# A change to a kernel

A Trainium2 kernel in raw Bass. Each change is traced through the code before it is run; then its result is given, and at the end why.

## The inputs

From the reference program:

~~~python
D_MODEL = 1024
BATCH = 1
SEQ = 256
DEPTH = 1
HEAD_DIM = 64
BLOCK = 128
DIL_PATTERNS = ((128, 1), (512, 4), (2048, 16))
N_DIL_GROUPS = 3
DIL_HEADS_PER_GROUP = 8
DIL_HEADS = N_DIL_GROUPS * DIL_HEADS_PER_GROUP
DIL_WIDTH = DIL_HEADS * HEAD_DIM
DIL_MERGED = DIL_HEADS_PER_GROUP * HEAD_DIM
SWA_WINDOW = 128
SWA_Q_HEADS = 16
SWA_KV_HEADS = 2
SWA_Q_WIDTH = SWA_Q_HEADS * HEAD_DIM
SWA_KV_WIDTH = SWA_KV_HEADS * HEAD_DIM
IN_WIDTHS = (DIL_WIDTH, DIL_WIDTH, DIL_WIDTH, SWA_Q_WIDTH, SWA_KV_WIDTH, SWA_KV_WIDTH, D_MODEL, D_MODEL)
IN_WIDTH = sum(IN_WIDTHS)
MOE_GROUPS = 4
EXPERTS_PER_GROUP = 8
N_EXPERTS = MOE_GROUPS * EXPERTS_PER_GROUP
TOP_K = 2
D_EXPERT = 512
RMS_EPS = 1e-6
DEPTH_2 = 2
N_EVEN = (DEPTH_2 + 1) // 2
N_ODD = DEPTH_2 // 2
POOL_DIM = D_MODEL // 2
POOL_WINDOWS = (2, 4, 8, 16)
N_POOL_GROUPS = len(POOL_WINDOWS)
POOL_GROUP_DIM = POOL_DIM // N_POOL_GROUPS
MLA_HEADS = 8
QK_NOPE_DIM = 64
QK_ROPE_DIM = 32
QK_DIM = QK_NOPE_DIM + QK_ROPE_DIM
def setup_inputs(seed=0):
    out = dict(first_inputs(seed))
    for name, value in second_inputs(seed + 1).items():
        if name != "x":
            out[name + "_2"] = value
    return out
def setup_inputs(seed=0):
    import zlib
    import numpy as np
    out = dict(_drawn_inputs(seed))
    spreads = {}
    factors = {'b_group': 5.099,
     'b_router': 3.162,
     'ev_norm_2': 4.15,
     'ev_pool_scale_2': 4.615,
     'ev_q_norm_2': 8.0,
     'ev_kv_norm_2': 8.0,
     'od_norm_2': 6.097,
     'od_b_rgate_2': 8.0,
     'od_b_igate_2': 8.0,
     'xa_norm_x_2': 8.0,
     'xa_norm_mem_2': 8.0,
     'ffn_norm_2': 3.079,
     'final_norm_2': 2.782}
    for name, (base, spread) in spreads.items():
        noise = np.random.default_rng([zlib.crc32(name.encode()), seed]).standard_normal(out[name].shape)
        drawn = base * np.exp(spread * noise) if base else spread * noise
        out[name] = __import__('jax').numpy.asarray(drawn.astype(out[name].dtype))
    for name, factor in factors.items():
        out[name] = (out[name] * factor).astype(out[name].dtype)
    return out
~~~

## The kernel

This version passes the check below. Parts that the changes do not touch are left out, as marked.

~~~python
# ... lines 1 to 4 stand in the diff
F32 = mybir.dt.float32
F32R = mybir.dt.float32r
I32 = mybir.dt.int32
ALU = mybir.AluOpType
ACT = mybir.ActivationFunctionType
AX = mybir.AxisListType
P = 128
T = 256
D = 1024
DC = D // P
HD = 64
GROUPS = ((128, 1), (512, 4), (2048, 16))
DIL_HEADS = 8
# ... lines 18 to 23 left out
SLOTS = 64
TWICE = (PAIRS_OUT - 1) // P
# ... lines 26 to 31 left out
MLA_H, NOPE, ROPE, QK = 8, 64, 32, 96
XA_H, XA_HD = 4, 256
# ... lines 34 to 37 left out
HL = 3
UNIT = 2048
# ... lines 40 to 47 left out
def shape_constants():
# ... lines 49 to 56 left out
    first = np.concatenate([*pats, np.eye(P),
                            np.broadcast_to(np.arange(N_GRP, 0, -1), (P, N_GRP)),
                            np.broadcast_to(np.arange(N_EXP, 0, -1), (P, N_EXP))], 1).astype(np.float32)
# ... lines 60 to 72 left out
    second = np.concatenate([causal, swap, put.reshape(P, -1), freq,
# ... lines 74 to 80 left out
def build(nc, t, out):
    with ExitStack() as ctx:
        def sb(name, shape, dt=F32):
            return ctx.enter_context(nc.sbuf_tensor(name, shape, dt))
        def sem(name):
            return ctx.enter_context(nc.semaphore(name))
# ... lines 87 to 91 left out
        whi = [sb(f"whi{i}", [P, UNIT], F32R) for i in range(HL)]
        wlo = [sb(f"wlo{i}", [P, UNIT], F32R) for i in range(HL)]
        xh = sb("xh", [P, DC, T], F32R)
        xl = sb("xl", [P, DC, T], F32R)
# ... lines 96 to 105 left out
        ps = ctx.enter_context(nc.psum_tensor("ps", [P, 8, 512], F32))
        pat = c1[:, 0:1024].rearrange("p (g k) -> p g k", g=4)
        ident = c1[:, 1024:1152]
# ... lines 109 to 128 left out
        qs = chunks(36 * T, 8)
        ks, vs = chunks(44 * T, 1), area(45 * T, 2, P)
        sg = chunks(46 * T, 16)
        lg, logits = area(54 * T, 2, 36), area(55 * T, T)
        route = area(50 * T, PAIRS_OUT + P + N_EXP + 1)
        row_no, before = route[:, 0:PAIRS_OUT], route[:, PAIRS_OUT:PAIRS_OUT + P]
# ... lines 135 to 152 left out
        both = area(58 * T + 960, SLOTS)
# ... lines 154 to 187 left out
        raw_landed = [sem(f"raw_landed{i}") for i in range(RAW)]
        hi_ready, lo_ready, unit_used = sem("hi_ready"), sem("lo_ready"), sem("unit_used")
        lin_evac = [sem("lin_evac0"), sem("lin_evac1")]
        x_landed = [sem(f"x_landed{b}") for b in range(4)]
        consts_landed, second_landed = sem("consts_landed"), sem("second_landed")
        vec_landed, out_landed, x_again = sem("vec_landed"), sem("out_landed"), sem("x_again")
        ones_set = sem("ones_set")
        first_landed = [sem(f"first_landed{q}") for q in range(4)]
        first_hi, first_lo = sem("first_hi"), sem("first_lo")
        sq_ready, ss_ready, ms_ready, rstd_ready = sem("sq_ready"), sem("ss_ready"), sem("ms_ready"), sem("rstd_ready")
        h_ready, xh_ready, xl_ready = sem("h_ready"), sem("xh_ready"), sem("xl_ready")
        dve_step = sem("dve_step")
        silu_done, hid_ready, ah_ready, al_ready = (sem("silu_done"), sem("hid_ready"),
# ... lines 201 to 206 stand in the diff
        route_grp, route_grp_exp, route_two, route_two_exp = sems("route_grp route_grp_exp route_two route_two_exp")
        ranks_go, ranks_mm, logits_turned, route_landed, moe_starts = sems(
            "ranks_go ranks_mm logits_turned route_landed moe_starts")
# ... lines 210 to 213 left out
        store_go = sem("store_go")
        r_silu, r_hid, r_hid_mm, r_hid_h, r_hid_l, r_y, y_stored, y_scaled, y_summed, y_turned = sems(
            "r_silu r_hid r_hid_mm r_hid_h r_hid_l r_y y_stored y_scaled y_summed y_turned")
        y_landed = [sem(f"y_landed{a}") for a in range(4)]
        x_summed, sums_there = sem("x_summed"), sem("sums_there")
# ... lines 219 to 229 left out
        pool_step = sem("pool_step")
        mem_again = sem("mem_again")
        lam_abs, lam_exp, lam_scale, lru_half, lru_r, lru_i, lru_x, lru_a, lru_kept, lru_t, lru_t_max, lru_root = sems(
            "lam_abs lam_exp lam_scale lru_half lru_r lru_i lru_x lru_a lru_kept lru_t lru_t_max lru_root")
        result = sem("result")
        units = []
        def kview(w):
            return w.rearrange("(k p) n -> p k n", p=P)
        def cut(w, kc, step, n=None):
# ... lines 239 to 245 left out
        u_in = cut(t["w_in"][0], DC, 256)
# ... lines 247 to 291 left out
        for w in ("od_w_rgate_2", "od_w_igate_2"):
            units.append((t[w][0].rearrange("h (k p) n -> p (h k) n", p=P), DC, 256))
# ... lines 294 to 297 left out
        trio0 = [0, ffn[0][1]]
        def wview(buf, u, kc, n):
            return buf[u % HL][:, 0:kc * n].rearrange("p (k n) -> p k n", k=kc)
# ... lines 301 to 308 stand in the diff
        def attention(kind, l=0):
# ... lines 310 to 318 stand in the diff
                            c = 4 * g + hh // 2
                            sc.append([(qd[lo:lo + HD, c, qt * P:qt * P + P], kd[lo:lo + HD, c, 0:nk])])
                            bi.append((g, float(sl[8 * g + hh]) * 8.0))
# ... lines 322 to 328 stand in the diff
                for c in range(8):
                    for qt in range(2):
                        nk = P * (qt + 1)
                        sc, bi, pv = [], [], []
                        for i in range(2):
                            h = 2 * c + i
                            kv = h // 8
                            kk = ks[:, 0, :] if kv == i else kswap[:, 0, :]
                            sc.append([(qs[HD * i:HD * i + HD, c, qt * P:qt * P + P], kk[HD * i:HD * i + HD, 0:nk])])
# ... lines 338 to 344 stand in the diff
                        nk = P * (qt + 1)
                        sc, pv = [], []
                        for i in range(2):
                            h = 2 * c + i
# ... lines 349 to 355 stand in the diff
                        sc = [[(xq[:, 2 * h + k, qt * P:qt * P + P], xk[:, 2 * h + k, :]) for k in range(2)]]
# ... lines 357 to 363 stand in the diff
        mem_sq, x_sq = chunks(8 * T, 8), chunks(24 * T, 8)
        ev_h = over("ev_h", 8 * T, [P, DC, T], F32R)
        ev_l = over("ev_l", 16 * T, [P, DC, T], F32R)
        first_rstd = area(42 * T, T)
        cosr, sinr, turns, spare = area(43 * T, T), area(44 * T, T), area(41 * T, T), area(42 * T, T)
# ... lines 369 to 371 left out
        mq, my = chunks(54 * T, 8), chunks(29 * T, 4)
        xq, xk = chunks(8 * T, 8), chunks(0, 8)
        xv = area(16 * T, 2, 1024)
        lgate, lxb, lxc = chunks(8 * T, 8), area(16 * T, 8, T + 4), chunks(25 * T, 8)
        lr, li, lrc = chunks(33 * T, 8), chunks(41 * T, 8), chunks(54 * T, 8)
# ... lines 377 to 383 stand in the diff
        lat, kv_scaled, kv_rstd, q_rstd = hbuf[:, 3:6, :], hbuf[:, 6:7, :], hbuf[:, 7, :], scr[:, 2048:2304]
        sil = [scr[:, 0:512], scr[:, 512:1024]]
        hid = [scr[:, 1024:1536], scr[:, 1536:2048]]
        lc_h, lc_l = over("lc_h", 41 * T, [P, 4, T], F32R), over("lc_l", 45 * T, [P, 4, T], F32R)
        og_h, og_l = over("og_h", 54 * T, [P, DC, T], F32R), over("og_l", 25 * T, [P, DC, T], F32R)
        def lru_in(part, h, k):
            return part[:, 2 * (h % 2) + k, :]
# ... lines 391 to 395 left out
        def _(sp):
# ... lines 397 to 399 left out
            def load(u, src, i=None, step=6):
# ... lines 401 to 404 left out
                kc, n = src.shape[1], src.shape[2]
# ... lines 406 to 412 left out
            def load_gated(p0, n, g, uu, d):
# ... lines 414 to 425 left out
                    load(p0 + 3 * n - 2, d(n // 2 - 1, 0))
                    load(p0 + 3 * n - 1, d(n // 2 - 1, 1))
                else:
# ... lines 429 to 435 stand in the diff
            def rows_of(m):
                return P if m < HEAVY else SLOTS if m < FEW else SLOTS // 2
# ... lines 438 to 511 left out
                sp.wait_ge(result, b + 1)
                sp.dma_start(out.rearrange("(c p) t -> p c t", p=P)[:, 2 * b:2 * b + 2, :],
                             hbuf[:, 2 * b:2 * b + 2, :]).then_inc(out_landed, 16)
# ... lines 515 to 521 stand in the diff
                pe.wait_ge(lo_ready, (0 if i is None else i * step) + u + 1)
            def weights_in(u, i=None, step=6):
                high_in(u, i, step)
                low_in(u, i, step)
            def high_first(o, blocks, u, i=None):
                fresh, st["fresh"] = st["fresh"], False
                high_in(u, i)
                for b, parts in enumerate(blocks):
                    for a, (wh, wl, h, l) in enumerate(parts):
# ... lines 531 to 541 left out
            def triple(o, parts, first=True, last=True, group=True):
                fresh, st["fresh"] = st["fresh"], False
                mm = None
                for a, (wh, wl, h, l) in enumerate(parts):
                    if fresh and a % 2 == 0:
                        split_in()
                    mm = nc.tensor.matmul(o, wh, h, start=first and a == 0, stop=False, skip_group_check=not group)
                    nc.tensor.matmul(o, wh, l, start=False, stop=False, skip_group_check=not group)
                    mm = nc.tensor.matmul(o, wl, h, start=False, stop=last and a == len(parts) - 1,
                                          skip_group_check=not group)
                return mm
            def lin_bank():
                m = st["lin"]
                st["lin"] += 1
                if m >= 2:
                    pe.wait_ge(lin_evac[m % 2], m // 2)
                return ps[:, 6 + m % 2, :].rearrange("p (c t) -> p c t", c=2)
            def feature_unit(u, hsrc=None, lsrc=None, half=None, bank=None):
                hsrc, lsrc = hsrc or xh, lsrc or xl
                _, kc, n = units[u]
                if half != 1:
                    if bank is None:
                        st["bank"] = lin_bank()
                    else:
                        st["bank"] = ps[:, bank, :].rearrange("p (c t) -> p c t", c=2)
                o = st["bank"]
                wh, wl = wview(whi, u, kc, n), wview(wlo, u, kc, n)
                if half is None:
                    widths = [min(P, n - at) for at in range(0, n, P)]
                    blocks = [[(wh[:, k, b * P:b * P + w], wl[:, k, b * P:b * P + w], hsrc[:, k, :], lsrc[:, k, :])
                               for k in range(kc)] for b, w in enumerate(widths)]
                    high_first([o[0:w, b, :] for b, w in enumerate(widths)], blocks, u).then_inc(unit_used, 1)
                    return
                if half == 0:
                    weights_in(u)
                w = min(P, n - half * P)
# ... lines 578 to 583 stand in the diff
                if not part:
                    st["bank"] = lin_bank()
                    high_in(u)
                o = st["bank"]
                wh, wl = wview(whi, u, kc, n), wview(wlo, u, kc, n)
                fresh, st["fresh"] = st["fresh"], False
                both = [(tt, k) for tt in range(2) for k in range(kc)]
                steps = [(p, tt, k) for p in range(2) for tt, k in both]
                if part is not None:
                    steps = steps[part * len(steps) // parts:(part + 1) * len(steps) // parts]
# ... lines 594 to 608 left out
            def squares(k, c, at=0, bank=5, both=False, col=0):
                st["sq"] += 1
                pe.wait_ge(sq_ready, st["sq"])
# ... lines 612 to 625 left out
            def opening(o, u, h, l, both=False, bank=5):
                kc, n = (units[u][1], units[u][2]) if units[u] else (DC, T)
                weights_in(u)
                wh, wl = wview(whi, u, kc, n), wview(wlo, u, kc, n)
# ... lines 630 to 655 left out
            def split_in():
                st["xl"] += 1
                pe.wait_ge(xl_ready, st["xl"])
            def all_out():
                for b in range(2):
                    pe.wait_ge(lin_evac[b], (st["lin"] + 1 - b) // 2)
            def score(s, step):
                if s >= 1:
                    pe.wait_ge(att_biased, s)
                for g, pairs in enumerate(step["scores"]):
                    o = score_bank(step, g)
# ... lines 667 to 672 stand in the diff
                    pe.wait_ge(att_pt, s)
                b = 0
                for g in range(len(step["scores"])):
                    for kt in range(step["nk"] // P):
                        mm = nc.tensor.transpose(ps[:, 2 + b // 4, (b % 4) * P:(b % 4) * P + P],
                                                 S[s % 3][:, g, kt * P:kt * P + P], ident)
                        b += 1
                mm.then_inc(att_turned, 1)
            def mix(s, step, PT):
                y = st["y"]
                pe.wait_ge(att_pt, s + 1)
                if y >= 2:
                    pe.wait_ge(att_out, y - 1)
                per = step["nk"] // P
# ... lines 687 to 709 stand in the diff
            def gated(p0, n, trio):
                def gu(u, j, jj, i=None):
                    for w, bank in ((u, 4 + (2 * j) % 4), (u + 1, 5 + (2 * j) % 4)):
# ... lines 713 to 717 left out
                        wh, wl = wview(whi, w, DC, T), wview(wlo, w, DC, T)
# ... lines 719 to 722 left out
                def down(u, j, jj, i=None, first=False, last=False):
                    high_in(u, i)
                    pe.wait_ge(al_ready, jj)
                    wh, wl = wview(whi, u, 2, D), wview(wlo, u, 2, D)
# ... lines 727 to 757 left out
            def experts(p0):
# ... lines 759 to 767 left out
                def unit(u, m, up, part, i=None):
                    add = 0 if i is None else i * LOOP
                    high_in(u, i, 6 * LOOP)
                    wh, wl = wview(whi, u, 4, 512), wview(wlo, u, 4, 512)
                    four = slice(4 * part, 4 * part + 4)
                    rows = {}
                    for s in passes(m):
# ... lines 775 to 785 left out
                        for k in range(4):
                            nc.tensor.matmul(o, h[:, k, :], wh[:, k, :], start=part == 0 and k == 0, stop=False)
# ... lines 788 to 790 left out
                    for s in passes(m):
                        for k in range(4):
                            mm = nc.tensor.matmul(ps[:, s % 2 + 2 * up, :], rows[s][0][:, k, :], wl[:, k, :], start=False,
                                                  stop=part == 1 and k == 3)
# ... lines 795 to 800 stand in the diff
                    if m >= HEAVY:
                        pe.wait_ge(pair_out, add + m - HEAVY + 1)
                        pe.wait_ge(r_hid, add + first)
# ... lines 804 to 810 stand in the diff
                    if first >= 1:
                        pe.wait_ge(r_hid_l, add + first)
                    if 1 <= m <= TWICE:
                        pe.wait_ge(r_y, first)
# ... lines 815 to 821 stand in the diff
                    first, last = passes(m)[0], passes(m)[-1]
                    wh, wl = wview(whi, u, 2, D), wview(wlo, u, 2, D)
                    w = P if m < HEAVY else SLOTS
# ... lines 825 to 838 left out
                    if half == 1:
                        rows_by(hid_l, wh)
                        low_in(u, i, 6 * LOOP)
                        rows_by(hid_h, wl, stop=True).then_inc(unit_used, 1)
# ... lines 843 to 858 left out
                pe.wait_ge(xh_ready, st["xl"])
                for c in range(4):
                    gather(c, False)
                pe.wait_ge(xl_ready, st["xl"])
# ... lines 863 to 890 left out
            wh, wl = wview(whi, 0, DC, 256), wview(wlo, 0, DC, 256)
# ... lines 892 to 919 left out
            wh, wl = wview(whi, u, DC, 256), wview(wlo, u, DC, 256)
            triple(o[:, 0, :], [(wh[:, k, 0:P], wl[:, k, 0:P], xh[:, k, :], xl[:, k, :]) for k in range(DC)])
            for tt in range(2):
                for k in range(DC):
# ... lines 924 to 927 left out
                    mm = nc.tensor.matmul(oo, h, wl[:, k, P:256], start=False, stop=k == DC - 1)
            mm.then_inc(unit_used, 1)
            all_out()
            pe.wait_ge(consts_landed, 48)
            nc.tensor.matmul(ps[0:HD, 5, 0:T], ident[:, HD:P], ks[:, 0, :], start=True, stop=True)
            nc.tensor.matmul(ps[HD:P, 5, 0:T], ident[:, 0:HD], ks[:, 0, :], start=True,
# ... lines 934 to 941 stand in the diff
                feature_unit(u, ah, al)
                if u == u_br[0]:
                    st["fresh"] = True
                feature_unit(u + 1)
            st["fresh"] = True
            residual(u_out)
            opening(lin_bank(), u_router, xb_h, xb_l)
# ... lines 949 to 1016 left out
            wh, wl = wview(whi, u_qup, 2, 768), wview(wlo, u_qup, 2, 768)
# ... lines 1018 to 1038 left out
            wh, wl = wview(whi, u_kvup, 1, 1024), wview(wlo, u_kvup, 1, 1024)
# ... lines 1040 to 1055 left out
            wh, wl = wview(whi, u_pool, 4, P), wview(wlo, u_pool, 4, P)
# ... lines 1057 to 1088 left out
            for a in range(2):
                u = u_rg + a
                weights_in(u)
                wh, wl = wview(whi, u, DC, 256), wview(wlo, u, DC, 256)
# ... lines 1093 to 1114 left out
        def _(act):
            st = dict(hi=0, lin=0, step=0, split=0, want=0, norm=0, sums=0, top=moe)
            def hi(u, i=None, step=6):
# ... lines 1118 to 1122 left out
                nc.scalar.activation(whi[u % HL][:, 0:n], raw[u % RAW][:, 0:n], ACT.Copy).then_inc(hi_ready, 1)
# ... lines 1124 to 1176 left out
            def stage(us, tokens=None):
                for a, u in enumerate(us):
                    ahead(u)
                    m = st["lin"]
                    if tokens and m % 2 == 0:
                        act.wait_ge(col_there, 1)
                        act.wait_ge(unit_used, u + 1)
                        for tt in range(2):
                            last = nc.scalar.activation(tokens(a)[:, tt, :], ps[:, 6, tt * T:(tt + 1) * T], ACT.Copy,
                                                        scale=rcol[:, tt:tt + 1])
                        last.then_inc(lin_evac[0], 1)
                    st["lin"] += 1
            def exps(s, step):
                act.wait_ge(att_max, s + 1)
                b, nk = s % 3, step["nk"]
# ... lines 1192 to 1197 left out
                if step["merged"]:
                    last = nc.scalar.activation(S[b][:, 0:n, 0:nk], S[b][:, 0:n, 0:nk], ACT.Exp,
                                                bias=sm[:, b, 3:4], scale=step["scale"], accum_out=sm[:, b, 6:7])
                else:
                    for g in range(n):
                        last = nc.scalar.activation(S[b][:, g, 0:nk], S[b][:, g, 0:nk], ACT.Exp,
                                                    bias=sm[:, b, 3 + g:4 + g], scale=step["scale"],
                                                    accum_out=sm[:, b, 6 + g:7 + g])
# ... lines 1206 to 1218 stand in the diff
                base = st["step"]
                exps(base, steps[0])
                for a, step in enumerate(steps):
                    if a + 1 < len(steps):
                        exps(base + a + 1, steps[a + 1])
                    copy_turned(base + a, step, PT)
# ... lines 1225 to 1227 left out
            def experts(p0):
# ... lines 1229 to 1244 left out
                def up_out(u, s, i=None):
                    act.wait_ge(unit_used, (0 if i is None else i * (6 * LOOP)) + u)
                    nc.scalar.activation(hid[s % 2], ps[:, 2 + s % 2, :], ACT.Copy).then_inc(pair_out, 1)
# ... lines 1248 to 1357 left out
            def y_scale(tt):
                act.wait_ge(y_landed[2 * tt], 16)
                first = y_back[:, 2 * tt, :]
                nc.scalar.activation(first, first, ACT.Copy, scale=gates[:, tt, 0:1]).then_inc(y_scaled, 1)
            def gated(p0, n, trio):
# ... lines 1363 to 1365 left out
                def high(j, ready, used=None, i=None):
# ... lines 1367 to 1369 left out
                    nc.scalar.activation(ah[:, 2 * (j % 2):2 * (j % 2) + 2, :],
                                         hid[j % 2].rearrange("p (c t) -> p c t", c=2), ACT.Copy).then_inc(ah_ready, 1)
# ... lines 1372 to 1375 left out
                if trio == 0:
                    act.wait_ge(lam_abs, 1)
                    nc.scalar.activation(lsm[:, 1, :], lsm[:, 0, :], ACT.Exp, scale=-1.0).then_inc(lam_exp, 1)
# ... lines 1379 to 1413 left out
            stage(u_in[0:12])
            stage(u_in[12:18], lambda a: vd[:, :, a * 256:(a + 1) * 256])
            stage(u_in[18:23])
            def gates_out(a):
# ... lines 1418 to 1424 stand in the diff
                    st["lin"] += 1
            attend(steps_a, PT_first, gates_out)
            split_highs(qs, u_in[-1] + 1)
            for k, u in enumerate(u_br):
                for half in range(2):
                    act.wait_ge(sg_scaled, 2 * k + half + 1)
                    two = sg[:, 8 * half + 2 * k:8 * half + 2 * k + 2, :]
                    nc.scalar.activation(two, two, ACT.Sigmoid).then_inc(gates_there, 1)
# ... lines 1433 to 1482 left out
            for b in range(2):
                last = nc.scalar.activation(hbuf[:, 4 * b:4 * b + 4, :], x[:, 4 * b:4 * b + 4, :], ACT.Square,
                                            scale=1.0 / 32)
# ... lines 1486 to 1515 left out
            nc.scalar.activation(cosr[0:QK, :], cosr[0:QK, :], ACT.Sin).then_inc(trig, 1)
# ... lines 1517 to 1528 left out
            for half in range(2):
                m = st["lin"] + half
                for b in range(2):
                    last = nc.scalar.activation(ypool[:, 2 * half + b, :],
                                                ps[:, 6 + m % 2, b * T:b * T + T], ACT.Identity,
                                                scale=vcol("pool_scale", 2 * half + b))
# ... lines 1535 to 1563 left out
            for a in range(4):
                stage(u_od[a:a + 1])
                if a in (2, 3):
                    two = slice(2 * a - 4, 2 * a - 2)
# ... lines 1568 to 1618 left out
        def _(dve):
# ... lines 1620 to 1652 left out
            def square(src, a, b):
                sq = v.tensor_tensor(hbuf[:, a:b, :], src[:, a:b, :], src[:, a:b, :], ALU.mult)
                if b - a == 2:
                    link(sq)
                    sq = v.tensor_tensor(hbuf[:, a, :], hbuf[:, a, :], hbuf[:, a + 1, :], ALU.add)
                sq.then_inc(sq_ready, 1)
            def norm(src, c, width, gain, dst=None, squared=False, done=None, at=0, bank=5, between=None,
# ... lines 1660 to 1666 left out
                to = hbuf if dst is None else dst
# ... lines 1668 to 1679 left out
            def root(width, to, bank=5, col=0):
# ... lines 1681 to 1683 left out
                v.reciprocal(to, to).then_inc(ms_ready, 1)
# ... lines 1685 to 1716 left out
            def all_out():
                for b in range(2):
                    dve.wait_ge(lin_evac[b], (st["lin"] + 1 - b) // 2)
            def add_sums(ready, gain=None):
                for b in range(4):
                    ready(b)
                    two = x[:, 2 * b:2 * b + 2, :]
# ... lines 1724 to 1746 left out
            def bias_max(s, step):
                dve.wait_ge(att_scored, s + 1)
                if s >= 3:
                    dve.wait_ge(att_turned, s - 2)
                b, nk, n = s % 3, step["nk"], len(step["scores"])
# ... lines 1752 to 1764 left out
                last.then_inc(att_biased, 1)
                dve.wait_ge(att_biased, s + 1)
# ... lines 1767 to 1772 left out
                    link(v.scalar_tensor_tensor(out=sm[:, b, 0:n], in0=sm[:, b, 0:n], scalar=step["scale"],
                                                in1=sink_row[:, step["sink"]:step["sink"] + n],
                                                op0=ALU.mult, op1=ALU.max))
                    v.tensor_scalar(sm[:, b, 3:3 + n], sm[:, b, 0:n], -1.0, None, ALU.mult).then_inc(att_max, 1)
                else:
                    v.tensor_scalar(sm[:, b, 3:3 + n], sm[:, b, 0:n], -step["scale"], None,
                                    ALU.mult).then_inc(att_max, 1)
            def probs(s, step):
                dve.wait_ge(att_exp, s + 1)
                b, nk, n = s % 3, step["nk"], len(step["scores"])
# ... lines 1783 to 1788 left out
                else:
                    for g in range(n):
# ... lines 1791 to 1794 left out
                        else:
                            last = v.tensor_scalar(S[b][:, g, 0:nk], S[b][:, g, 0:nk], sm[:, b, 9 + g:10 + g], None,
                                                   ALU.mult)
                last.then_inc(att_probs, 1)
            def attend(steps, y_of, between=None):
                base = st["step"]
                def out(a):
                    step = steps[a]
# ... lines 1803 to 1810 stand in the diff
                bias_max(base, steps[0])
                bias_max(base + 1, steps[1])
                for a, step in enumerate(steps):
                    probs(base + a, step)
                    if a >= 2:
                        out(a - 2)
                    if a + 2 < len(steps):
                        bias_max(base + a + 2, steps[a + 2])
# ... lines 1819 to 1822 left out
                dve.wait_ge(att_out, st["y"])
                st["step"] += len(steps)
            def experts(p0):
# ... lines 1826 to 1836 left out
                def hidden(s):
                    dve.wait_ge(r_silu, s + 1)
                    v.tensor_tensor(hid[s % 2], ps[:, 2 + s % 2, :], sil[s % 2], ALU.mult).then_inc(r_hid, 1)
# ... lines 1840 to 2050 left out
            dve.wait_ge(unit_used, u_in[22] + 1)
# ... lines 2052 to 2059 left out
            def gates_ahead(a):
                if a == 21:
                    dve.wait_ge(att_out, 4)
# ... lines 2063 to 2073 left out
            for k, u in enumerate(u_br):
                two = slice(2 * k, 2 * k + 2)
# ... lines 2076 to 2082 left out
                v.tensor_tensor(hbuf[:, two, :], bank(m), sd, ALU.mult).then_inc(lin_evac[m % 2], 1)
# ... lines 2084 to 2089 left out
                v.tensor_tensor(hbuf[:, two, :], hbuf[:, two, :], ss, ALU.add).then_inc(h_ready, 1)
# ... lines 2091 to 2101 left out
            def wide(a, n):
# ... lines 2103 to 2124 left out
            v.tensor_tensor(col(4, 4), gl, wide(0, 4), ALU.subtract).then_inc(route_grp, 1)
# ... lines 2126 to 2160 left out
            two = row[:, 0:2 * TWICE].rearrange("p (j b) -> p j b", b=2)
# ... lines 2162 to 2166 left out
            v.tensor_tensor(both, ident[:, 0:SLOTS], ident[:, SLOTS:], ALU.add).then_inc(both_set, 1)
# ... lines 2168 to 2191 left out
            def fold(to, done):
                link(v.tensor_tensor(to[:, 0:4, :], to[:, 0:4, :], to[:, 4:8, :], ALU.add))
                link(v.tensor_tensor(to[:, 0:2, :], to[:, 0:2, :], to[:, 2:4, :], ALU.add))
                v.tensor_tensor(to[:, 0, :], to[:, 0, :], to[:, 1, :], ALU.add).then_inc(done, 1)
# ... lines 2196 to 2211 left out
            for b in range(4):
                dve.wait_ge(y_turned, b + 1)
                two = x[:, 2 * b:2 * b + 2, :]
                v.tensor_tensor(two, ps[:, b, :].rearrange("p (c t) -> p c t", c=2), two, ALU.add).then_inc(x_summed, 1)
# ... lines 2216 to 2276 left out
            v.tensor_tensor(kr[0:QK, :], kr[0:QK, :], hbuf[0:QK, 0, :], ALU.add).then_inc(kr_turned, 1)
# ... lines 2278 to 2287 left out
            v.tensor_tensor(mq[0:QK, :, :], mq[0:QK, :, :], hbuf[0:QK, :, :], ALU.add).then_inc(mq_turned, 1)
# ... lines 2289 to 2392 left out
        def _(pool):
            pool.wait_ge(att_mixed, len(steps_a))
# ... lines 2395 to 2449 left out
            g.tensor_copy(mk[NOPE:QK, :, :], kr[NOPE:QK, :].unsqueeze(1).broadcast_to([ROPE, MLA_H, T])).then_inc(
                mk_rope_there, 1)
            pool.wait_ge(att_mixed, len(steps_a) + len(steps_m) + len(steps_x[0]))
# ... lines 2453 to 2490 left out
~~~

## The check

Each version is built for the chip and then run in the instruction-level simulator with its race detector on. The run must end, and the outputs must be finite and agree with the reference within bounds. A version can fail by a data race, a semaphore race, a deadlock, NaN or inf, wrong values, a read of memory that it has not written, or a refusal by the build. The simulator fills memory that was never written with NaN and refuses most reads of bytes that still belong to an earlier tile.

## Change 1, to the kernel above

~~~diff
--- before.py
+++ after.py
@@ -1,4 +1,5 @@
 from contextlib import ExitStack
+from itertools import product
 import numpy as np
 import concourse.bass as bass
 from concourse import mybir
@@ -201,6 +202,7 @@
                                                                 sem("ah_ready"), sem("al_ready"))
         att_scored, att_biased, att_max, att_exp, att_probs = (sem("att_scored"), sem("att_biased"), sem("att_max"),
                                                                sem("att_exp"), sem("att_probs"))
+        third_scored = sem("third_scored")
         att_turned, att_pt, att_mixed, att_out = sem("att_turned"), sem("att_pt"), sem("att_mixed"), sem("att_out")
         def sems(names):
             return [sem(n) for n in names.split()]
@@ -301,8 +303,25 @@
         def usize(u):
             return units[u][1] * units[u][2] if units[u] else UNIT
         def score_bank(step, g):
+            if "head" in step:
+                bank, at = 0 if step["head"] == 0 else 5, g * T
+                if step["nk"] == P:
+                    bank, at = step["head"], g * P
+                elif g == 2:
+                    bank, at = 1, step["head"] * T
+                return ps[:, bank, at:at + step["nk"]]
             at = g * T if len(step["scores"]) == 3 else g * 512
             return ps[:, at // 512, at % 512:at % 512 + step["nk"]]
+        def mixed_bank(step, y):
+            if step["half_bank"]:
+                return ps[:, 4, y % 2 * T:y % 2 * T + T]
+            return ps[:, 4 + y % 2, :]
+        def turned_in(PT, s, step):
+            return PT[s % 4 if "head" in step else s % 2]
+        def turned_free(s, step):
+            if "head" in step:
+                return s - 3
+            return s - 3 if s in (2 * DIL_HEADS, 2 * DIL_HEADS + 1) else s - 1
         def gather_bank(c, low):
             return c if low else 4 + c % 4
         compact = nc.dram_tensor("compact_y", (WIDE, D), F32, kind="Internal").ap()
@@ -310,9 +329,8 @@
             steps = []
             if kind == "dil":
                 sl = slopes(24)
-                for hh in range(DIL_HEADS):
-                    lo = HD * (hh % 2)
-                    for qt in range(2):
+                for pair, qt, head in product(range(DIL_HEADS // 2), range(2), range(2)):
+                        hh, lo = 2 * pair + head, HD * head
                         nk = P * (qt + 1)
                         sc, bi, pv = [], [], []
                         for g in range(3):
@@ -322,7 +340,7 @@
                             for kt in range(qt + 1):
                                 pv.append((vd[:, kt, (8 * g + hh) * HD:(8 * g + hh + 1) * HD], g, kt))
                         steps.append(dict(nk=nk, qt=qt, scores=sc, bias=bi, merged=True, sink=None, scale=0.125,
-                                          pv=[(lo, 0, pv)], last=hh % 2 == 1 and qt == 1,
+                                          head=head, half_bank=True, pv=[(lo, 0, pv)], last=hh % 2 == 1 and qt == 1,
                                           y=[qd[:, hh // 2, :]]))
             elif kind == "swa":
                 sl = slopes(SWA_HEADS)
@@ -338,7 +356,7 @@
                             bi.append((3, float(sl[h]) * 8.0))
                             pv.append((HD * i, 0, [(vs[:, kt, kv * HD:(kv + 1) * HD], i, kt) for kt in range(qt + 1)]))
                         steps.append(dict(nk=nk, qt=qt, scores=sc, bias=bi, merged=False, sink=2 * c, scale=0.125,
-                                          pv=pv, last=qt == 1, y=[qs[:, c, :]]))
+                                          half_bank=True, pv=pv, last=qt == 1, y=[qs[:, c, :]]))
             elif kind == "mla":
                 for c in range(4):
                     for qt in range(2):
@@ -349,7 +367,7 @@
                             sc.append([(mq[0:QK, h, qt * P:qt * P + P], mk[0:QK, h, 0:nk])])
                             pv.append((HD * i, 0, [(mv[:, kt, h * HD:(h + 1) * HD], i, kt) for kt in range(qt + 1)]))
                         steps.append(dict(nk=nk, qt=qt, scores=sc, bias="causal", merged=False, sink=None,
-                                          scale=float(QK) ** -0.5, pv=pv, last=qt == 1, y=[my[:, c, :]]))
+                                          half_bank=False, scale=float(QK) ** -0.5, pv=pv, last=qt == 1, y=[my[:, c, :]]))
             else:
                 for h in range(XA_H):
                     for qt in range(2):
@@ -357,7 +375,7 @@
                         pv = [(0, k, [(xv[:, kt, (2 * h + k) * P:(2 * h + k + 1) * P], 0, kt) for kt in range(2)])
                               for k in range(2)]
                         steps.append(dict(nk=T, qt=qt, scores=sc, bias=None, merged=False, sink=None,
-                                          scale=float(XA_HD) ** -0.5, pv=pv, last=qt == 1, by_key=l == 0,
+                                          half_bank=False, scale=float(XA_HD) ** -0.5, pv=pv, last=qt == 1, by_key=l == 0,
                                           y=[xq[:, 2 * h, :], xq[:, 2 * h + 1, :]]))
             return steps
         kr = area(24 * T, T)
@@ -377,7 +395,8 @@
         reset, keep, lsm = area(49 * T, T), area(51 * T, T), area(50 * T, 10, 8)
         kswap = x[:, 6:7, :]
         S = [scr[:, b * 768:(b + 1) * 768].rearrange("p (g k) -> p g k", g=3) for b in range(3)]
-        PT_first = [x[:, 3 * b:3 * b + 3, :].rearrange("p c (b q) -> p (c b) q", q=P) for b in range(2)]
+        PT_first = [v.rearrange("p c (b q) -> p (c b) q", q=P)
+                    for v in (x[:, 0:3, :], x[:, 3:6, :], sg[:, 8:11, :], sg[:, 11:14, :])]
         PT_mla = [area((33 + 2 * b) * T, 4, P) for b in range(2)]
         PT_later = [area((54 + 2 * b) * T, 4, P) for b in range(2)]
         hbuf = scr[:, 0:2048].rearrange("p (c t) -> p c t", c=8)
@@ -429,7 +448,7 @@
                     load(p0 + 3 * n - 1, d(n // 2, 0))
             wg = t["w_e_gate"][0].rearrange("e (h p k) n -> h e p k n", p=P, h=2)
             wu = t["w_e_up"][0].rearrange("e (h p k) n -> h e p k n", p=P, h=2)
-            wdn = t["w_e_down"][0].rearrange("e (h k p) n -> h e p k n", p=P, h=2)
+            wdn = t["w_e_down"][0].rearrange("e (h p k) n -> h e p k n", p=P, h=2)
             def row_start(m, i=None):
                 at = start_i[0:1, m:m + 1] if i is None else start_i[0:1, bass.ds(i * LOOP + m, 1)]
                 return sp.value_load(at, min_val=0, max_val=PAIRS_OUT)
@@ -515,7 +534,7 @@
             sp.wait_ge(out_landed, 64)
         @block.tensor
         def _(pe):
-            st = dict(lin=0, sq=0, step=0, xl=0, y=0, fresh=False)
+            st = dict(lin=0, sq=0, step=0, xl=0, y=0, fresh=False, third=0)
             def high_in(u, i=None, step=6):
                 pe.wait_ge(hi_ready, (0 if i is None else i * step) + u + 1)
             def low_in(u, i=None, step=6):
@@ -578,6 +597,18 @@
                 mm = triple(o[0:w, half, :], [(wh[:, k, half * P:half * P + w], wl[:, k, half * P:half * P + w],
                                                hsrc[:, k, :], lsrc[:, k, :]) for k in range(kc)])
                 if half == 1:
+                    mm.then_inc(unit_used, 1)
+            def fourth_unit(u, part):
+                _, kc, n = units[u]
+                if part == 0:
+                    st["bank"] = lin_bank()
+                    weights_in(u)
+                b, ks = part // 2, range(part % 2 * kc // 2, (part % 2 + 1) * kc // 2)
+                wh, wl = wview(whi, u, kc, n), wview(wlo, u, kc, n)
+                mm = triple(st["bank"][:, b, :], [(wh[:, k, b * P:b * P + P], wl[:, k, b * P:b * P + P], xh[:, k, :],
+                                                   xl[:, k, :]) for k in ks],
+                            first=part % 2 == 0, last=part % 2 == 1)
+                if part == 3:
                     mm.then_inc(unit_used, 1)
             def token_unit(u, part=None, parts=1):
                 _, kc, n = units[u]
@@ -667,6 +698,40 @@
                     for a, (q, k) in enumerate(pairs):
                         mm = nc.tensor.matmul(o, q, k, start=a == 0, stop=a == len(pairs) - 1)
                 mm.then_inc(att_scored, 1)
+            def score_two(s, first, second):
+                if s >= 1:
+                    pe.wait_ge(att_biased, s)
+                turns = ((0, 2), (1, 0), (0, 0), (1, 1), (0, 1), (1, 2))
+                wide = first["nk"] > P
+                for n, (a, g) in enumerate(turns):
+                    step = (first, second)[a]
+                    q, k = step["scores"][g][0]
+                    if n == 5 and wide:
+                        pe.wait_ge(third_scored, st["third"])
+                    mm = nc.tensor.matmul(score_bank(step, g), q, k, start=True, stop=True)
+                    if n == 0 and wide:
+                        st["third"] += 1
+                        mm.then_inc(third_scored, 1)
+                    if n >= 4:
+                        mm.then_inc(att_scored, 1)
+            def mix_two(s, first, second, PT):
+                y = st["y"]
+                pe.wait_ge(att_pt, s + 2)
+                if y >= 2:
+                    pe.wait_ge(att_out, y - 1)
+                at, per = first["qt"] * P, first["nk"] // P
+                n = len(first["pv"][0][2])
+                for a in range(n):
+                    for b, step in enumerate((first, second)):
+                        lo, _, pv = step["pv"][0]
+                        v, g, kt = pv[a]
+                        mm = nc.tensor.matmul(mixed_bank(step, y)[lo:lo + HD, at:at + P], v,
+                                              turned_in(PT, s + b, step)[:, g * per + kt, :], start=a == 0,
+                                              stop=a == n - 1)
+                        if a == n - 1:
+                            mm.then_inc(att_mixed, 1)
+                if second["last"]:
+                    st["y"] += 1
             def turn(s, step):
                 pe.wait_ge(att_probs, s + 1)
                 if s >= 1:
@@ -687,23 +752,36 @@
                 for lo, k, pv in step["pv"]:
                     for a, (v, g, kt) in enumerate(pv):
                         w = v.shape[1]
-                        mm = nc.tensor.matmul(ps[lo:lo + w, 4 + y % 2, k * T + step["qt"] * P:k * T + step["qt"] * P + P],
-                                              v, PT[s % 2][:, g * per + kt, :], start=a == 0, stop=a == len(pv) - 1)
+                        at = k * T + step["qt"] * P
+                        mm = nc.tensor.matmul(mixed_bank(step, y)[lo:lo + w, at:at + P], v,
+                                              turned_in(PT, s, step)[:, g * per + kt, :], start=a == 0,
+                                              stop=a == len(pv) - 1)
                 mm.then_inc(att_mixed, 1)
                 if step["last"]:
                     st["y"] += 1
             def attend(steps, PT, between=None):
                 base = st["step"]
-                score(base, steps[0])
-                score(base + 1, steps[1])
+                def two(a):
+                    return a < len(steps) and "head" in steps[a]
+                if two(0):
+                    score_two(base, steps[0], steps[1])
+                else:
+                    score(base, steps[0])
+                    score(base + 1, steps[1])
                 for a, step in enumerate(steps):
                     s = base + a
                     if between:
                         between(a)
-                    if a + 2 < len(steps):
+                    if two(a + 2):
+                        if a % 2 == 0:
+                            score_two(s + 2, steps[a + 2], steps[a + 3])
+                    elif a + 2 < len(steps):
                         score(s + 2, steps[a + 2])
                     turn(s, step)
-                    if a >= 1:
+                    if a >= 1 and two(a - 1):
+                        if a % 2 == 0:
+                            mix_two(s - 2, steps[a - 2], steps[a - 1], PT)
+                    elif a >= 1:
                         mix(s - 1, steps[a - 1], PT)
                 mix(base + len(steps) - 1, steps[-1], PT)
                 st["step"] += len(steps)
@@ -795,6 +873,8 @@
                         if m < TWICE and up and part and s % 2 == 0:
                             mm.then_inc(first_done, 1)
                     mm.then_inc(unit_used, 1)
+                def features(src, k):
+                    return src.rearrange("s (h p k) -> s h k p", h=2, k=2)[:, k // 2, k % 2, :]
                 def turn_hidden(m, i=None):
                     add = 0 if i is None else i * LOOP
                     first = passes(m)[0]
@@ -804,7 +884,7 @@
                         for at, src in ((0, sil), (256, hid)):
                             for k in range(4):
                                 mm = nc.tensor.matmul(ps[:, 6, at + k * SLOTS:at + (k + 1) * SLOTS],
-                                                      src[first % 2][:, k * P:k * P + P], both, start=True, stop=True)
+                                                      features(src[first % 2], k), both, start=True, stop=True)
                         mm.then_inc(r_hid_mm, 1)
                         return
                     pe.wait_ge(r_hid, add + passes(m)[-1] + 1)
@@ -815,7 +895,7 @@
                     for s in passes(m):
                         for k in range(4):
                             mm = nc.tensor.transpose(ps[:, 6 + s - first, k * P:k * P + P],
-                                                     hid[s % 2][:, k * P:k * P + P], ident)
+                                                     features(hid[s % 2], k), ident)
                         mm.then_inc(r_hid_mm, 1)
                 def down(half, u, m, i=None):
                     add = 0 if i is None else i * LOOP
@@ -934,8 +1014,7 @@
                              stop=True).then_inc(kswap_mm, 1)
             pe.wait_ge(kswap_there, 1)
             def gates_between(a):
-                if a % 2 == 0:
-                    feature_unit(u_in[23 + a // 4], half=a % 4 // 2)
+                fourth_unit(u_in[23 + a // 4], a % 4)
             attend(steps_a, PT_first, gates_between)
             split_in()
             for u in u_br:
@@ -1206,13 +1285,14 @@
                 last.then_inc(att_exp, 1)
             def copy_turned(s, step, PT):
                 act.wait_ge(att_turned, s + 1)
-                if s >= 2:
-                    act.wait_ge(att_mixed, s - 1)
+                if turned_free(s, step) > 0:
+                    act.wait_ge(att_mixed, turned_free(s, step))
+                to = turned_in(PT, s, step)
                 n = len(step["scores"]) * step["nk"] // P
-                last = nc.scalar.activation(PT[s % 2][:, 0:min(n, 4), :],
+                last = nc.scalar.activation(to[:, 0:min(n, 4), :],
                                             ps[:, 2, 0:min(n, 4) * P].rearrange("p (b q) -> p b q", q=P), ACT.Copy)
                 if n > 4:
-                    last = nc.scalar.activation(PT[s % 2][:, 4:n, :],
+                    last = nc.scalar.activation(to[:, 4:n, :],
                                                 ps[:, 3, 0:(n - 4) * P].rearrange("p (b q) -> p b q", q=P), ACT.Copy)
                 last.then_inc(att_pt, 1)
             def attend(steps, PT, between=None):
@@ -1418,7 +1498,7 @@
                 k = a // 4
                 if a == 21:
                     split_high(qd[:, 0:4, :], ah[:])
-                if a % 4 == 2:
+                if a % 4 == 3:
                     u = u_in[23 + k]
                     ahead(u)
                     evac(u, st["lin"], sg[:, 2 * k:2 * k + 2, :])
@@ -1803,8 +1883,9 @@
                     if step["last"]:
                         dve.wait_ge(att_mixed, base + a + 1)
                         w = len(step["y"])
-                        v.tensor_copy(y_of(st["yk"], w), ps[:, 4 + st["y"] % 2, 0:w * T].rearrange("p (c t) -> p c t",
-                                                                                    c=w)).then_inc(att_out, 1)
+                        v.tensor_copy(y_of(st["yk"], w),
+                                      mixed_bank(step, st["y"])[:, 0:w * T].rearrange("p (c t) -> p c t",
+                                                                                      c=w)).then_inc(att_out, 1)
                         st["y"] += 1
                         st["yk"] += w
                 st["yk"] = 0
~~~

### Trace

1. Hunks in order.
- Import `product`; new semaphore `third_scored`.
- `score_bank`: dilated ("head") steps use bank `head` when narrow, and banks 0/5/1 when wide. `mixed_bank`: halves of bank 4. `turned_in`: four PT slots. `turned_free`: new slot waits.
- `attention`: order pair, qt, head; fields `head` and `half_bank`.
- `PT_first`: two slots added in `sg[:, 8:14]`.
- `wdn`: `(h p k)` instead of `(h k p)`.
- PE: `fourth_unit`, `score_two`, `mix_two`, a new `attend`, and `features` in `turn_hidden`.
- ACT: `copy_turned` waits and slots; evacuation at `a % 4 == 3`. DVE: `out` reads `mixed_bank`.

2. Step count. `steps_a` holds 16 dilated and 16 SWA steps. Dilated s = 0..15 gives pair s//4, qt (s//2)%2, head s%2, so each (even, odd) pair has one qt. `last` holds at s = 3, 7, 11, 15.

3. `score_two` increments. Turns n=0,2,4 are the first step (g 2,0,1) and n=1,3,5 the second (g 0,1,2). `if n >= 4` gives one increment once each step's last score is written. TensorE matmuls complete in program order, so att_scored s+1 covers the first step and s+2 the second.

4. Score banks. Narrow: head 0 in bank 0 and head 1 in bank 1, 384 columns each. Wide: head 0 has bank 0 columns 0:512 and bank 1 columns 0:256; head 1 has bank 5 columns 0:512 and bank 1 columns 256:512. Each matmul fits one bank. Do the two row tiles (partitions 0:64 and 64:128) collide in bank 1? n=0 increments `third_scored` and n=5 waits for `st["third"]`, 1 then 2 and so on, which orders them. No other bank of one call takes both row tiles.

5. Reuse across calls: `pe.wait_ge(att_biased, s)` means every earlier step has been read, and covers banks 0, 1 and 5. Bank 5's earlier kswap product is closed by `kswap_there`.

6. Does the vector read of the first step meet n=5 in bank 1? att_scored s+1 comes at n=4, so `bias_max` may start while n=5 writes columns 256:512. The bytes are disjoint but the bank is shared. The Trainium skill's PSUM page counts a bank × quadrant collision even for disjoint columns, and no semaphore orders these two. If g=0 and g=1 in bank 0 are biased before g=2, each 256-column PSUM read costs roughly (120+256)/0.96 ns, while n=5 is the immediately following matmul. The read order stands in omitted lines. This stays a live risk at bank level; at byte level there is none.

7. Bank 4 is similar. `out(3)` reads columns 0:256 (y=0); `mix_two(4, 5)` writes columns 256:384 (y=1). The mix waits att_pt 6, which needs turn(5) and thus probs(5). DVE runs `out(3)` immediately after probs(5), while PE must first do six transposes and ACT two copies. Temporal separation is likely, but no completion wait states it. Same-half reuse is closed by `att_out, y - 1`: y=2 waits 1. Accumulation: heads lie in different quadrants, and successive groups in a quadrant are sequential. A new `start` clears bits of finished groups only, leaving their data intact.

8. PT slots. Dilated s reuses s-4, needing att_mixed s-3. s=4 waits 1, s=7 waits 4, s=15 waits 12. `mix_two` increments first then second, so the counts match. SWA s=16 takes slot 0, last used by 12, and waits 13; s=17 waits 14. s=18 reuses 16 and waits 17; s=31 waits 30. Later attentions use s-1 as before.

9. New memory: `sg[:, 8:11]` and `sg[:, 11:14]`, six blocks of 128 each. ACT writes them before PE reads, under att_pt s+2. The first gate evacuation into chunks 8:10 is at a=19, after unit_used from `fourth_unit(27, 3)`; `mix_two(14, 15)` is at PE a=16, earlier in order. Chunks 0:7 are disjoint. The printed areas put these chunks at 54T..60T, beyond qs, ks and vs; other early tenants are omitted.

10. PE loop first trips. Before the loop: score_two(0). a=0: score_two(2) needs att_biased 2, given up front; turn(0). a=1: turn(1). a=2: score_two(4) needs biased 4, from `bias_max(3)` at DVE a=1, which needs turned 1. Then turn(2) and mix_two(0, 1) at att_pt 2. a=4: score_two(6) needs biased 6, from DVE a=3; then mix_two(2, 3). DVE `out(3)` at a=5 needs mixed 4, already issued. No cycle.

11. Transition. a=14: score(16), turn(14), mix_two(12, 13). a=15: score(17), turn(15). a=16: score(18), turn(16), mix_two(14, 15). ACT copy(16) needs 13, satisfied at a=14. DVE out(15) at a=17 needs 16, issued at a=16. a=17: mix(16), so copy(18) at 17 can proceed. The last mix(31) gives 32, matching Pool's `len(steps_a)`.

12. Gate unit, kc=8. Parts 0..3 take block 0 k 0:4, block 0 k 4:8, then block 1 likewise. `first` falls on parts 0 and 2, `last` on 1 and 3, and block 1 starts after block 0 ended. unit_used increments once at part 3, before PE turn(a). ACT evacuates at a%4==3, so the PE part comes first. Next `lin_bank` alternates 6/7. The left-out `gates_ahead` body could wait on unit_used at a=2. PE reaches a=3 after turn(2), whose probs are already issued, so that would still be reachable.

13. MoE down. Weight row is h·256 + 2p + k; `features(src, k)` gives column (k//2)·256 + 2p + k%2. Chunks 0,1 are half 0 and chunks 2,3 half 1. Contraction indices agree for both the `both` product and the transpose. The operand is a stride-2 SBUF read with partitions in dim 0, which is legal. Each partition's source in DRAM becomes contiguous.

14. Weighing. Slots, counts, layouts and accumulation flags close, and no byte is shared unordered. The riskiest accesses are the split banks 1 and 4, between PE writes and DVE reads. Row tiles are closed by `third_scored`; the DVE side rests on timing: `out` follows probs(5) at once, while the mix needs att_pt 6. A check by bank over unordered pairs would report a data race; a check by bytes or actual overlap would likely pass. The forecast is a pass, with B as the clear alternative.

Verdict before the run: it passes the check (chance of passing: 62 in 100).

### Result

The version failed with a data race.

~~~text
PsumBankConflict: PSUM bank conflict (core 0): DVE READ(ps) and the earlier PE WRITE(ps) both use PSUM bank 1, partitions 0-31, and nothing orders them: the earlier instruction is PE instruction #1160 and engine DVE is only synchronized with PE instructions through #1159.
Prior Instruction I-2889 :  PE Matmult wait:S[third_scored]>=1 out=[dt.float32@ps_set+768:[[4096, 128], [1, 256]]] in=[dt.float32@arena_set+1020928:[[15872, 64], [1, 256]], dt.float32@arena_set+1017984:[[15872, 64], [1, 128]]] start_tensor_calc=True stop_tensor_calc=True tile_size=(64, 128) tile_position=(64, 0)  update:S[att_scored]++1
Current Instruction I-12778 : DVE TensorScalarPtr out=[dt.float32@scr_set+2048:[[2304, 128], [1, 256]]] in=[dt.float32@c1_set+512:[[1188, 128], [1, 256]], -0.15749013423919678, dt.float32@ps_set+512:[[4096, 128], [1, 256]]] op0=AluOpType.mult reverse0=False op1=AluOpType.add reverse1=False apply_transpose=False is_tensor_scalar_addr=False is_scalar_tensor_tensor=True is_tensor_tensor_scan=False negate_second_output=False  update:S[att_biased]++1
~~~

## Trying a fix

Step 6 found it: PE #1160 is turn n=5, writing bank 1; the DVE read waits only for #1159, turn n=4. `bias_max` must wait for both. Bank 4 repeats the slip in SWA: `mix(16)` waits `att_out` 3, while `out(15)` supplies the fourth.

~~~diff
--- before.py
+++ after.py
@@ -747,5 +747,7 @@
                 y = st["y"]
                 pe.wait_ge(att_pt, s + 1)
-                if y >= 2:
+                if step["half_bank"]:
+                    pe.wait_ge(att_out, y)
+                elif y >= 2:
                     pe.wait_ge(att_out, y - 1)
                 per = step["nk"] // P
@@ -1826,5 +1828,5 @@
                 dve.wait_ge(rstd_ready, st["norm"])
             def bias_max(s, step):
-                dve.wait_ge(att_scored, s + 1)
+                dve.wait_ge(att_scored, s + 2 - step.get("head", 1))
                 if s >= 3:
                     dve.wait_ge(att_turned, s - 2)
~~~

Head 0 now waits for the pair's second increment, issued in the same `score_two`, so no cycle arises. SWA mixes wait for every earlier bank 4 read: `mix(16)` needs `out(15)`, which needs only `mix_two(14, 15)`. Dilated mixes need no new wait, since `turn(6)` waits for `probs(6)`, which follows `out(3)`. The left-out tenants of `sg` and the permuted down weights remain the risk; a pass is likely. Chance of passing: 85 in 100.

The patched version passed the check.

The run confirms that the check reports no fault in the patched version, which was not run on a chip. The patch cures both orderings. Narrow head 0 steps also wait for head 1's scores, which their banks do not require, and SWA mixes give up overlap with the previous `out`. The bank 4 hunk was not tested alone. The forecast's "which needs only `mix_two(14, 15)`" is false: DVE issues `probs(17)` ahead of `out(15)`. No cycle shows in the printed lines; the body of `gates_ahead` is partly left out, and there the passing run is the evidence.

## Why change 1 failed

The Trainium skill's PSUM page decides it: guard by bank × quadrant, not by address, since simultaneous accesses raise `PSUM_COLLISION` even on disjoint columns. Before the change, `score` incremented after a step's last matmul and waited for the earlier bias reads; mixes alternated whole banks.

A chip is at risk only if the accesses overlap in time. In bank 1 no wait rules that out.

The trace in hindsight. Step 6 found the exact pair and said "no semaphore orders these two", then weighed read durations and kept it as "a live risk at bank level". Step 14 left open that the check might judge by bytes or actual overlap. The check's description does not say that bytes alone count, and step 6 had already cited the bank rule. Following `att_scored` to n=4 showed that the wait cannot cover n=5, on any schedule.

Step 7 treated bank 4 the same way, but its pair is in fact ordered, so "no completion wait states it" is false. PE issues `mix_two(4, 5)` after `turn(6)`, which waits `att_probs` 7, and DVE runs `probs(6)` after `out(3)`. Step 14 repeats the error where it says that `out` and the mix rest on timing. Nor do step 7's six transposes and two copies all follow `probs(5)`: step 5 is narrow, so `att_pt` 6 then needs only three transposes and one copy.

The unordered pairs come later, and steps 7 and 11 missed them. In the failing version `mix(16)` follows `turn(17)`, and DVE runs `out(15)` only after `probs(17)`. So `mix(16)` (y=4) may write columns 0:128 of bank 4 while `out(15)` (y=3) reads 256:512. `mix(18)` against `out(17)` is the same case with the halves exchanged. Step 14's "no byte is shared unordered" answers the wrong question.

The patched version makes the SWA mixes wait `att_out, y`. Whether a bank 4 pair would have been reported next was not run.

To carry over. When two engines access one PSUM bank in the same quadrant, check that a chain of waits puts one access wholly before the other, even where their columns are disjoint. The semaphore values that a reader has waited for must together come after every write by another engine to that bank and quadrant that is not itself held until the read is done. An estimate of durations does not close an unordered pair.
